# A change to a kernel

A Trainium2 kernel in raw Bass. Each change is traced through the code before it is run; then its result is given, and at the end why.

## The inputs

From the reference program:

~~~python
D_MODEL = 1024
BATCH = 1
SEQ = 256
DEPTH = 1
CTX_LEN = 256
GRID_W = 64
EPS = 1e-6
HG_HEADS = 4
HG_DK = 128
HG_DV = 128
HG_KDIM = HG_HEADS * HG_DK
HG_WIDTH = HG_HEADS * HG_DV
CHUNK = 32
HY_WIDTH = 512
HY_SHORT = 3
HY_EMB = 33
HY_FILTER_HIDDEN = 64
HY_FILTER_SCALE = 0.05
HY_DECAY_TARGET = 1e-2
HY_FAST_PCT = 0.3
HY_SLOW_PCT = 1.5
SPLIT_POINTS = (HG_KDIM, 2 * HG_KDIM, 3 * HG_KDIM, 3 * HG_KDIM + HG_WIDTH,
                3 * HG_KDIM + 2 * HG_WIDTH, 3 * HG_KDIM + 2 * HG_WIDTH + 3 * HY_WIDTH)
IN_WIDTH = 3 * HG_KDIM + 2 * HG_WIDTH + 3 * HY_WIDTH + 2 * D_MODEL
N_GROUPS = 4
EXPERTS_PER_GROUP = 8
TOP_K = 2
D_EXPERT = 512
F32 = jnp.float32
DEPTH_2 = 2
N_EVEN = (DEPTH_2 + 1) // 2
N_ODD = DEPTH_2 // 2
M_HEADS = 4
M_HEAD_DIM = D_MODEL // M_HEADS
M_WIDTH = M_HEADS * M_HEAD_DIM
M_CHUNK = 128
M_CONV = 3
P_WINDOWS = (2, 4, 8, 16)
P_GROUPS = len(P_WINDOWS)
P_GROUP_DIM = D_MODEL // P_GROUPS
P_WIDTH = P_GROUPS * P_GROUP_DIM
N_GATE = 4 * M_HEADS
def setup_inputs(seed=0):
    out = dict(first_inputs(seed))
    for name, value in second_inputs(seed + 1).items():
        if name != "x":
            out[name + "_2"] = value
    return out
def setup_inputs(seed=0):
    import zlib
    import numpy as np
    out = dict(_drawn_inputs(seed))
    spreads = {}
    factors = {'ctx': 7.865,
     'c_ctx': 8.0,
     'ada_b': 2.954,
     'norm1_g': 3.154,
     'hgrn_lb': 4.976,
     'hgrn_norm_g': 6.464,
     'hy_conv_b': 8.0,
     'hy_filt_b1': 3.851,
     'hy_filt_freq1': 5.291,
     'hy_filt_freq2': 6.272,
     'moe_router_g_b': 8.0,
     'moe_router_e_b': 4.723,
     'b_mod_2': 2.702,
     'g_pre_2': 3.625,
     'g_post_2': 6.809,
     'ab_mnorm_2': 8.0,
     'ab_pool_scale_2': 8.0,
     'c_sink_2': 64.0}
    for name, (base, spread) in spreads.items():
        noise = np.random.default_rng([zlib.crc32(name.encode()), seed]).standard_normal(out[name].shape)
        drawn = base * np.exp(spread * noise) if base else spread * noise
        out[name] = __import__('jax').numpy.asarray(drawn.astype(out[name].dtype))
    for name, factor in factors.items():
        out[name] = (out[name] * factor).astype(out[name].dtype)
    return out
~~~

## The kernel

This version passes the check below. Parts that the changes do not touch are left out, as marked.

~~~python
import functools
from contextlib import ExitStack
import numpy as np
import concourse.bass as bass
from concourse import mybir
F32 = mybir.dt.float32
I32 = mybir.dt.int32
ALU = mybir.AluOpType
ACT = mybir.ActivationFunctionType
AXX = mybir.AxisListType.X
P = 128
D = 1024
DT = D // P
T = 256
# ... lines 15 to 27 left out
POOLS = (2, 4, 8, 16)
# ... lines 29 to 40 left out
def shape_constants():
# ... lines 42 to 55 left out
    im_n = im.copy()
# ... lines 57 to 59 left out
    im_0 = im.copy()
    im_0[:, 0] = 0.0
    re_n = re[:, :P].copy()
# ... lines 63 to 65 left out
    bwd = fk[(n - np.arange(T)) % n].copy()
# ... lines 67 to 113 left out
def layout(inputs):
# ... lines 115 to 130 left out
    a["vecs"] = np.concatenate([cols(vectors[n]) for n, _ in _COLS], 1)
# ... lines 132 to 166 left out
    def take(self, *shape):
        n = int(np.prod(shape))
        n_even = n + n % 2
        assert self.at + n_even <= self.words, (self.at, n_even, self.words)
        flat = self.tensor[:, self.at:self.at + n]
        self.at += n_even
        if len(shape) == 1:
            return flat
        names = "abcdef"[:len(shape)]
        spec = f"p ({' '.join(names)}) -> p {' '.join(names)}"
        return flat.rearrange(spec, **{k: v for k, v in zip(names[1:], shape[1:])})
def bc(ap, shape):
    return ap.broadcast_to(shape)
def build(nc, d, out):
    ctx = ExitStack()
    with ctx:
        def sb(name, shape, dt=F32):
            return ctx.enter_context(nc.sbuf_tensor(name, shape, dt))
        def sem(name):
            return ctx.enter_context(nc.semaphore(name))
# ... lines 187 to 196 left out
        X = sb("X", [P, DT, T2])
# ... lines 198 to 207 left out
        WORK = 33300
        work = sb("work", [P, WORK])
        f_slot = [work[:, WORK - (3 + i) * SLOT // 2:WORK - (2 + i) * SLOT // 2] for i in range(4)]
        ar = Arena(work, WORK)
        bank = [ctx.enter_context(nc.psum_tensor(f"bank{i}", [P, 512], F32)) for i in range(8)]
# ... lines 213 to 216 left out
        early_slot = [work[:, WORK - (i + 1) * SLOT:WORK - i * SLOT] for i in range(N_EARLY)]
# ... lines 218 to 296 left out
        def chunk_wait(pe, c):
            _, s, turns, _ = chunks[c]
            pe.wait_ge(slot_filled[s], 16 * turns)
# ... lines 300 to 303 left out
        def load_chunk(sp, c):
            src, s, _, displaced = chunks[c]
# ... lines 306 to 356 left out
        def modulate_dve(dve, halves):
            rows = norm_rows_dve(dve)
            for k in range(DT):
                for j in halves:
# ... lines 361 to 363 left out
                    nc.vector.scalar_tensor_tensor(out=H[:, k, s], in0=X[:, k, s], scalar=coef[:, j, k:k + 1],
# ... lines 365 to 395 left out
        def loads_sync(sp, c):
            if c == 0:
                sp.dma_start(X[:, :, 0:T], d["x"]).then_inc(x_in, 16)
                sp.dma_start(pos, d["pos"]).then_inc(x_in, 16)
            elif c == 1:
                sp.dma_start(X[:, :, T:T2], d["ctx"]).then_inc(ctx_in, 16)
# ... lines 402 to 472 left out
        def mod_act(act, chain):
# ... lines 474 to 483 left out
            squares_act(act, X, H, slice(0, T2))
            def spectrum(m):
                act.wait_ge(k_mm, m + 1)
                nc.scalar.copy(hyk[:, m, :], bank[K_BANKS[m]][:])
# ... lines 488 to 497 left out
        def mod_dve(dve, chain):
# ... lines 499 to 520 left out
            nc.vector.tensor_tensor(X[:, :, 0:T], X[:, :, 0:T], pos, ALU.add).then_inc(x_ready, 1)
# ... lines 522 to 627 left out
        def in1_act(act, chain):
            for j in range(4):
                b = next_tile(act)
                nc.scalar.copy(qT[:, j, :], b[:, 0:T]).then_inc(proj_out, 1)
# ... lines 632 to 636 left out
            for t in range(4):
                b = next_tile(act)
                nc.scalar.copy(vN[:, t, :], b[:]).then_inc(proj_out, 1)
# ... lines 640 to 669 left out
        def ctx_rows(dr, t):
            n = 2 * (TT * dr + t)
            return X[:, n:n + 2, T:T2]
        def ctx_row_head(dr, t, h):
            return X[:, 2 * (TT * dr + t) + h // 2, T + (h % 2) * P:T + (h % 2 + 1) * P]
# ... lines 675 to 682 left out
        def gla_pe(pe):
# ... lines 684 to 688 left out
            def tiles(n):
                for _ in range(n):
                    next(fill)
            fill = (None for c in range(5, 12) for _ in project(c))
# ... lines 693 to 783 left out
            for _ in fill:
                pass
        def gla_act(act, chain):
            taken = [0]
            def tiles(n):
                for _ in range(n):
# ... lines 790 to 792 left out
                    if i < 8:
                        nc.scalar.copy(H[:, i, T:T2], b[:, 0:T]).then_inc(proj_out, 1)
                    elif i < 12:
                        if i == 8:
                            act.wait_ge(gq_done, 6)
                        nc.scalar.copy(x0_raw[:, i - 8, :], b[:, 0:T]).then_inc(proj_out, 1)
# ... lines 799 to 823 left out
            for n in range(4):
                act.wait_ge(ctxT_mm, n + 1)
                nc.scalar.copy(ctx_rows(n // TT, n % TT), bank[n][:].rearrange("p (a t) -> p a t", a=2)).then_inc(ctxT_out, 1)
# ... lines 827 to 830 left out
            for dr in range(2):
                ins = nc.scalar.copy(st_all[:, 0, dr, :, :].rearrange("p h v -> p (h v)"), bank[6 + dr][:])
            ins.then_inc(st_ready, 1)
            act.dma_start(X[:, :, T:T2], d["ctx_2"]).then_inc(ctx2_in, 16)
            for n in range(4):
                act.wait_ge(kdT_mm, n + 1)
                nc.scalar.copy(kd_rows[:, n // TT, n % TT, :], bank[6 + n % 2][:]).then_inc(kdT_out, 1)
# ... lines 838 to 841 left out
            for t in range(TT):
                act.wait_ge(uT_mm, t + 1)
                nc.scalar.copy(un[:, t, :], bank[U_BANKS[t]][:]).then_inc(uT_out, 1)
# ... lines 845 to 848 left out
            for m in range(4):
                act.wait_ge(u_mm, m + 1)
                nc.scalar.copy(uf[:, m, :], bank[U_BANKS[m]][:]).then_inc(u_out, 1)
# ... lines 852 to 854 left out
            squares_act(act, X, H, slice(T, T2))
# ... lines 856 to 989 left out
        def merge_act(act, chain):
# ... lines 991 to 993 left out
            for k in range(DT):
                act.wait_ge(x1_done, k + 1)
                nc.scalar.activation(H[:, k, 0:T], X[:, k, 0:T], ACT.Square).then_inc(sq_ready, 1)
            std_act(act, T)
        def merge_dve(dve, chain):
# ... lines 999 to 1012 left out
            for j in range(DT):
                dve.wait_ge(wo_mm, j + 1)
                nc.vector.scalar_tensor_tensor(out=X[:, j, 0:T], in0=bank[6 + j % 2][:, 0:T], scalar=mod1[:, 16 + j, 0:1],
                                               in1=X[:, j, 0:T], op0=ALU.mult, op1=ALU.add).then_inc(x1_done, 1)
            norm_inv_dve(dve, T)
        turns = {"pe_a": 0, "act_a": 0, "dve_a": 0, "pe_d": 0, "dve_d": 0, "raw_act": 0, "raw_dve": 0}
        wide_from = {}
        marks = {}
        A_NARROW, D_NARROW, A_WIDE, D_WIDE = (4, 5), (6, 7), (0, 1, 2, 3), (4, 5, 6, 7)
        a_mm, a_out, d_mm, d_out = sem("a_mm"), sem("a_out"), sem("d_mm"), sem("d_out")
        def turn_bank(key, narrow, wide):
            i = turns[key]
            turns[key] += 1
# ... lines 1026 to 1048 left out
        def a_seen(n=1):
            turns["dve_a"] += n
            return turns["dve_a"]
        def d_take(dve):
            b, i = turn_bank("dve_d", D_NARROW, D_WIDE)
            dve.wait_ge(d_mm, i + 1)
            return b
        def weave(a, b, na, nb):
            live = [(a, na), (b, nb)]
            while live:
                for g, n in tuple(live):
                    for _ in range(n):
# ... lines 1061 to 1096 left out
        NPOOL = len(POOLS)
# ... lines 1098 to 1105 left out
        class Mixer:
            def __init__(self, hf, wide):
# ... lines 1108 to 1112 left out
                self.qk = [ar.take(8, T) for _ in range(pairs)] * (2 // pairs)
                self.m_kv, self.m_kv_end = ar.mark() - 8 * T, ar.mark()
                self.va = [ar.take(TT, 2, MD + 1) for _ in range(pairs)] * (2 // pairs)
                m_hn = ar.mark()
                self.hn = [ar.take(TT, 2 * MD) for _ in range(pairs)] * (2 // pairs)
                self.kw = ar.take(2, TT, MD)
                self.m_kw_end = ar.mark()
# ... lines 1120 to 1131 left out
                self.pm = ar.take(NPOOL, 2, T)
                self.yp = ar.take(DT, T)
                if wide:
                    self.pool_w, self.pool_inv = ar.take(2 * NPOOL, MD), ar.take(NPOOL, T)
                    sil = ar.take(2, 512)
                    self.yo = self.qk[0]
                else:
                    assert ar.mark() <= end_raw
                    ar.to(top)
                    sil = self.pm.rearrange("p a b t -> p a (b t)")
                    self.yo = flat_tiles(self.pp, DT, T)
                self.sil = [sil[:, i, :] for i in range(2)]
                early = self.ym if wide else work[:, m_hn:m_hn + DT * T].rearrange("p (n t) -> p n t", t=T)
# ... lines 1145 to 1164 left out
        def w_done(m, n):
            if m.hf == 1:
                last_use[X_AT[n]] = (a_mm, turns["pe_a"])
        def f_src(i):
# ... lines 1169 to 1171 left out
            if i == F_POOL + 1:
                return f_slot[i % NF][:, 0:NPOOL * T].rearrange("p (g t) -> p g t", t=T), d["pool_inv"]
# ... lines 1174 to 1239 left out
        def mlstm_pe(pe, m, h):
# ... lines 1241 to 1259 left out
            kw_at = turns["pe_a"]
# ... lines 1261 to 1290 left out
        def pool_pe(pe, m):
# ... lines 1292 to 1297 left out
            for g in range(NPOOL):
                pe.wait_ge(pm_done, NPOOL * m.hf + g + 1)
                b = d_turn(pe)
                for j in range(2):
                    for k in range(2):
                        mm = nc.tensor.matmul(b[:, j * T:(j + 1) * T], w[:, 2 * g + k, j * P:(j + 1) * P], m.pm[:, g, k, :], start=(k == 0), stop=(k == 1), skip_group_check=True)
# ... lines 1304 to 1328 left out
        def tiles_act(act, m, n, take, split=True):
# ... lines 1330 to 1337 left out
        def raw_act(act, m, b, pair):
            i = turns["raw_act"]
            turns["raw_act"] += 1
# ... lines 1341 to 1343 left out
            nc.scalar.copy(m.raw[:, i % 2, :, 1:T + 1], b[:].rearrange("p (j t) -> p j t", j=2)).then_inc(a_out, 1)
        def va_act(act, m, hp):
            for t in range(TT):
# ... lines 1347 to 1352 left out
                nc.scalar.copy(m.va[hp][:, t, :, 0:MD], b[:].rearrange("p (h e) -> p h e", h=2)).then_inc(a_out, 1)
# ... lines 1354 to 1427 left out
        def pp_act(act, m, b, g):
            act.wait_ge(pads_ready, m.hf + 2)
            nc.scalar.copy(m.pp[:, 2 * g:2 * g + 2, LP:LP + T], b[:].rearrange("p (j t) -> p j t", j=2)).then_inc(a_out, 1)
# ... lines 1431 to 1440 left out
        def out_act(act, m):
            for r in range(4):
# ... lines 1443 to 1447 left out
                if r == 0 and m.hf == 0:
                    act.wait_ge(pm_done, NPOOL)
                halves = b[:].rearrange("p (j t) -> p j t", j=2)
                nc.scalar.activation(H[:, 2 * r:2 * r + 2, m.s], halves, ACT.Square).then_inc(sq_ready, 2)
                nc.scalar.copy(m.yo[:, 2 * r:2 * r + 2, :], halves).then_inc(a_out, 1)
# ... lines 1453 to 1457 left out
        def next_squares_act(act, m, ready, count):
            for k in range(DT):
                act.wait_ge(ready, count + k + 1)
                nc.scalar.activation(H[:, k, m.s], X[:, k, m.s], ACT.Square).then_inc(sq_ready, 1)
# ... lines 1462 to 1469 left out
        def conv_dve(dve, chain, m, c):
            i = turns["raw_dve"]
            turns["raw_dve"] += 1
# ... lines 1473 to 1527 left out
        def gate_cols_dve(dve, chain, m):
# ... lines 1529 to 1537 left out
            dve.wait_ge(d_out, turns["dve_d"])
# ... lines 1539 to 1621 left out
                for j in range(2):
                    n = 4 * hp + 2 * hl + j
                    nc.vector.tensor_scalar(m.ym[:, n, :], b[:, j * T:(j + 1) * T], vec("mng", n, n + 1), None, ALU.mult).then_inc(ym_done, 1)
                dve.wait_ge(ym_done, 8 * m.hf + 4 * hp + 2 * hl + 2)
                nc.vector.sem_inc(d_out, 1)
            yield
        def ones_dve(m):
            for va in m.va[:1 + m.hf]:
                nc.vector.memset(va[:, :, :, MD:MD + 1], 1.0)
            return nc.vector.memset(m.raw, 0.0)
        def pads_dve(m):
            nc.vector.memset(m.pone, 1.0)
            return nc.vector.memset(m.pp, 0.0)
        def pool_mean_dve(dve, chain, m, g, no):
            if m.hf == 0:
                dve.wait_ge(f_in[(F_POOL + 1) % NF], 16 * ((F_POOL + 1) // NF + 1))
                inv = f_slot[(F_POOL + 1) % NF][:, 0:NPOOL * T].rearrange("p (g t) -> p g t", t=T)
            else:
                dve.wait_ge(pool_in, 32)
                inv = m.pool_inv
            half = POOLS[g] // 2
            dve.wait_ge(a_out, no)
            dve.wait_ge(pads_ready, m.hf + 2)
            row = m.pp[:, 2 * g:2 * g + 2, :].rearrange("p k t -> p (k t)")
            chain.link(nc.vector.tensor_tensor_scan(m.pcum, m.pone, row, 0.0, ALU.mult, ALU.add))
            cu = m.pcum.rearrange("p (r t) -> p r t", t=ROWP)
            o = m.pm[:, g, :, :]
            chain.link(nc.vector.tensor_tensor(o, cu[:, :, LP + half - 1:LP + half - 1 + T], cu[:, :, LP - half - 1:LP - half - 1 + T], ALU.subtract))
            chain.link(nc.vector.tensor_tensor(o, o, bc(inv[:, g, :].unsqueeze(1), [P, 2, T]), ALU.mult))
            nc.vector.tensor_tensor(o, o, m.pp[:, 2 * g:2 * g + 2, LP:LP + T], ALU.subtract).then_inc(pm_done, 1)
        def pool_dve(dve, chain, m, c):
            for g in (2 * c, 2 * c + 1):
                pool_mean_dve(dve, chain, m, g, a_seen())
                yield
# ... lines 1656 to 1671 stand in the diff
                n = 2 * g + j
                ins = nc.vector.tensor_scalar(m.yp[:, n, :], b[:, j * T:(j + 1) * T], vec("psc", n, n + 1), None, ALU.mult)
            ins.then_inc(d_out, 1)
        def mixed_dve(dve, m):
            for g in range(NPOOL):
                mixed_group_dve(dve, m, g)
                yield
            marks["mixed", m.hf] = turns["dve_d"]
        def pg_dve(dve, m, c, split=True):
            for g in (2 * c, 2 * c + 1):
                if split:
                    yield
                dve.wait_ge(a_out, a_seen())
                dve.wait_ge(d_out, marks["mixed", m.hf])
                y = m.yp[:, 2 * g:2 * g + 2, :].rearrange("p j t -> p (j t)")
                nc.vector.tensor_tensor(y, y, m.sil[g % 2], ALU.mult).then_inc(yp_done, 1)
                yield
        def out_dve(dve, m):
            for r in range(4):
                yield
                yield
                yield
                a_seen()
                yield
        def post_dve2(dve, chain, m):
            L, V = chain.link, nc.vector
            norm_inv_turn(dve)
            L(V.tensor_tensor(gcoef[:, m.j, :], vec("gpost", 0, 8), mod2[:, 16:24, m.j], ALU.mult))
            yield
            rows = d_take(dve)
            scaled_to = {}
            for k in range(DT + 1):
                if k < DT:
                    V.scalar_tensor_tensor(out=m.yo[:, k, :], in0=m.yo[:, k, :], scalar=gcoef[:, m.j, k:k + 1], in1=rows[:, 0:T],
# ... lines 1706 to 1708 left out
                if k >= 1:
                    dve.wait_ge(chain.s, scaled_to[k - 1])
                    V.tensor_tensor(X[:, k - 1, m.s], X[:, k - 1, m.s], m.yo[:, k - 1, :], ALU.add).then_inc(x_new, 1)
            V.sem_inc(d_out, 1)
            yield
        def next_dve(dve, chain, m, g, mod, at_scale):
# ... lines 1715 to 1718 left out
            for k in range(DT):
                mod_use["dve"] += 1
                nc.vector.scalar_tensor_tensor(out=H[:, k, m.s], in0=X[:, k, m.s], scalar=coef[:, m.j, k:k + 1], in1=rows[:, 0:T],
# ... lines 1722 to 1729 left out
        acc = ar.take(TT, D)
# ... lines 1731 to 1747 left out
        el, eq8, key8, oh1, oh2, tm8 = (ar.take(TT, 8) for _ in range(6))
# ... lines 1749 to 1756 left out
        def router_pe(pe):
# ... lines 1758 to 1799 left out
            for _ in head:
                pass
        def router_act(act, chain):
# ... lines 1803 to 1807 left out
            for n in range(4):
                act.wait_ge(hrow_mm, n + 1)
                nc.scalar.copy(hrows[:, n // 2, (n % 2) * 512:(n % 2 + 1) * 512], bank[2 + n % 2][:]).then_inc(hrow_out, 1)
# ... lines 1811 to 1815 left out
            for _ in head:
                pass
        def router_dve(dve, chain):
# ... lines 1819 to 1822 left out
            ones_dve(mixers[0]).then_inc(pads_ready, 1)
# ... lines 1824 to 1861 left out
            V.tensor_scalar(ranked[both, :], slot_no[both, 0:NX], rank[both, :], None, ALU.is_equal).then_inc(lane_out, 1)
            dve.wait_ge(lane_mm, 2)
            L(V.tensor_copy(ids, bank[3][:, 0:NX]))
            L(V.tensor_scalar(last_col[:, 0:1], bank[3][:, NX:NX + 1], float(NX * CAP_WIDE + 1), None, ALU.is_ge))
            L(V.tensor_scalar(last_col[:, 1:2], bank[3][:, NX + N_WIDE:NX + N_WIDE + 1], float(NX * CAP_SLIM + 1), None, ALU.is_ge))
            V.tensor_tensor(over, last_col[:, 0:1], last_col[:, 1:2], ALU.max).then_inc(ids_out, 1)
            dve.wait_ge(rt_e, 2)
            L(V.tensor_reduce(r2[:, :, 0], ex4, AXX, ALU.add))
            L(V.tensor_scalar(r1, r3, 1.0, None, ALU.add))
            L(V.tensor_tensor(r2, r2, r1, ALU.mult))
            L(V.reciprocal(r2, r2))
            L(V.tensor_tensor(r3, r2, r3, ALU.mult))
            L(V.tensor_tensor(oh1, oh1, bc(r2, s8), ALU.mult))
            L(V.tensor_tensor(oh2, oh2, bc(r3, s8), ALU.mult))
            L(V.tensor_tensor(oh1, oh1, oh2, ALU.add))
            for g in range(NG):
                L(V.tensor_tensor(comb[:, :, g * NE:(g + 1) * NE], oh1, bc(oh4[:, :, g:g + 1], s8), ALU.mult))
            dve.wait_ge(place_mm, 2)
            L(V.tensor_tensor(by_expert[:, :, 0:NX], bank[0][:, 0:2 * NX].rearrange("p (t e) -> p t e", e=NX), member, ALU.mult))
            V.tensor_copy(by_expert[:, :, NX:2 * NX], comb).then_inc(lane_out, 1)
            dve.wait_ge(lane_mm, 3)
            V.tensor_copy(by_lane[both, :], bank[2][both, 0:T]).then_inc(lane_out, 1)
            dve.wait_ge(lane_mm, 4)
            L(V.tensor_scalar(place.rearrange("p t e -> p (t e)"), bank[0][:, 0:2 * NX], -1.0, None, ALU.add))
            L(V.tensor_copy(comb_s.rearrange("p t e -> p (t e)"), bank[1][:, 0:2 * NX]))
        ar.to(m_moe)
        moe_ring_free = sem("moe_ring_free")
        wg, wu, wd = d["moe_w_gate"], d["moe_w_up"], d["moe_w_down"]
        PASSES = [(N_WIDE + 4 * i, 4) for i in range((NX - N_WIDE) // 4)] + [(2 * i, 2) for i in range(N_WIDE // 2)]
        NPASS = len(PASSES)
        HALF = SLOT // 2
        NHALF, N_EXTRA = 9, 3
        NSTEP = 5
        gath = ar.take(DT, P)
# ... lines 1896 to 1904 stand in the diff
        half_slot = ring_half[4:6] + extra[0:1] + ring_half[0:4] + extra[1:3]
        step_in = [sem(f"step_in{i}") for i in range(NSTEP)]
        step_used = sem("step_used")
        load_at, filled_to = [], []
        for p, (_, experts) in enumerate(PASSES):
            for i in range(6):
                load_at.append(load_at[-1] + PASSES[(6 * p + i - 1) // 6][1] if load_at else 0)
                filled_to.append(16 * experts + (filled_to[-NSTEP] if len(filled_to) >= NSTEP else 0))
        gate_mm, up_mm, down_mm, silu_out, hid_out = sem("gate_mm"), sem("up_mm"), sem("down_mm"), sem("silu_out"), sem("hid_out")
# ... lines 1914 to 1920 stand in the diff
        def expert_src(w, e):
            s = w[e:e + 1] if isinstance(e, int) else w[bass.ds(e, 1), :, :]
            return s.rearrange("e p n -> p (e n)")
        def half_src(w, e, half):
            return w[bass.ds(e, 1), :, half * HALF:(half + 1) * HALF].rearrange("e p n -> p (e n)")
        def sparse_sync(sp):
            for p, (first, experts) in enumerate(PASSES):
                e = [sp.value_load(ids[0:1, first + i:first + i + 1], min_val=0, max_val=NX - 1) for i in range(experts)]
                for j, w in enumerate((wg, wu, wd)):
                    for half in range(2):
                        n = 6 * p + 2 * j + half
                        for i in range(experts):
                            at = load_at[n] + i
                            if at >= NHALF:
                                sp.wait_ge(step_used, step_of[at - NHALF] + 1)
                            sp.dma_start(half_slot[at % NHALF], half_src(w, e[i], half)).then_inc(step_in[n % NSTEP], 16)
        step_of = [n for n in range(6 * NPASS) for _ in range(PASSES[n // 6][1])]
        FILL_FOUR, FILL_TWO = (2, 2, 2, 2, 2, 2, 2, 1, 1), (0, 0, 0, 1, 0, 1, 0, 0, 0)
        def fill(body, p, i):
            for _ in range((FILL_FOUR if PASSES[p][1] == 4 else FILL_TWO)[i]):
                next(body, None)
        def start(body):
            for _ in range(4):
                next(body, None)
        def finish(body):
            for _ in body:
                pass
        def moe_sync(sp):
            sp.wait_ge(stage_done, 3 * 4)
            sp.wait_ge(ids_out, 1)
            v = sp.value_load(over[0:1, 0:1], min_val=0, max_val=1)
            with sp.If(v == 0):
                sparse_sync(sp)
            with sp.Else():
                sp.wait_ge(stage_done, 3 * 5)
                dense_sync(sp)
        def counts():
            return [dict(x) for x in (turns, norm_use, mod_use)]
        def set_back(to):
            for x, y in zip((turns, norm_use, mod_use), to):
# ... lines 1961 to 1981 left out
            with act.Else():
                dense_act(act)
                finish(body_act(act, chain))
            assert counts() == after and chain.n == n_after
        def moe_dve(dve, chain):
            v = dve.value_load(over[0:1, 0:1], min_val=0, max_val=1)
            at, n = counts(), chain.n
            with dve.If(v == 0):
                sparse_dve(dve, body_dve(dve, chain), chain)
            after, n_after = counts(), chain.n
            set_back(at)
            chain.n = n
            with dve.Else():
                dense_dve(dve, chain)
                finish(body_dve(dve, chain))
            assert counts() == after and chain.n == n_after
        def row_ids_dve(dve, chain):
            L = chain.link
            V = nc.vector
            shape = [P, TT, NX]
            rows = bc(lane_row.unsqueeze(1), shape)
            L(V.tensor_scalar(spot, place, 0.0, None, ALU.is_ge))
            L(V.tensor_tensor(spot_w, place, rows, ALU.add))
            L(V.tensor_scalar(spot_w, spot_w, 1.0, None, ALU.add))
            L(V.tensor_tensor(spot, spot, spot_w, ALU.mult))
            for j in range(2):
                L(V.tensor_reduce(row_of[:, j, :], spot, AXX, ALU.max))
                L(V.tensor_tensor(spot_w, spot, bc(row_of[:, j, :].unsqueeze(2), shape), ALU.is_equal))
                L(V.tensor_tensor(spot_w, spot_w, comb_s, ALU.mult))
                L(V.tensor_reduce(row_w[:, j, :], spot_w, AXX, ALU.add))
                if j == 0:
                    L(V.tensor_tensor(spot_w, spot, bc(row_of[:, j, :].unsqueeze(2), shape), ALU.is_lt))
                    L(V.tensor_tensor(spot, spot, spot_w, ALU.mult))
            L(V.tensor_scalar(row_of, row_of, -1.0, 0.0, ALU.add, ALU.max))
# ... lines 2016 to 2023 stand in the diff
                                            in_offset=bass.IndirectOffsetOnAxis(ap=row_id[:, j, t:t + 1], axis=0)).then_inc(rows_in, 16)
        def sparse_pe(pe, body):
            def gather(p):
                pe.wait_ge(pick_ready, p + 1)
                if p >= 2:
                    pe.wait_ge(py_out, 2 * p - 2)
                for k in range(DT):
                    for t in range(TT):
                        mm = nc.tensor.matmul(bank[2 + k // 4][:, (k % 4) * P:(k % 4 + 1) * P], hrows[:, t, k * P:(k + 1) * P], pick[:, t, :],
                                              start=(t == 0), stop=(t == 1), skip_group_check=True)
                    if k % 4 == 3:
                        mm.then_inc(gath_mm, 1)
            def project(p, b, n, at):
                experts = PASSES[p][1]
                w = P // experts
                for half in range(2):
                    pe.wait_ge(step_in[(n + half) % NSTEP], filled_to[n + half])
                    for k in range(4 * half, 4 * half + 4):
                        for e in range(experts):
                            rows = slice(e * w, (e + 1) * w)
                            mm = nc.tensor.matmul(bank[b][rows, :], gath[:, k, rows], half_slot[(load_at[n + half] + e) % NHALF][:, (k % 4) * 512:(k % 4 + 1) * 512],
                                                  start=(k == 0), stop=(k == DT - 1), skip_group_check=True)
                    mm.then_inc(step_used, 1)
                    if at + half < 3:
                        fill(body, p, at + half)
            def down(p, n):
                experts = PASSES[p][1]
                w = P // experts
                for half in range(2):
                    pe.wait_ge(step_in[(n + half) % NSTEP], filled_to[n + half])
                    for f in range(2 * half, 2 * half + 2):
                        for side in range(2):
                            for e in range(experts):
                                rows = slice(e * w, (e + 1) * w)
                                at = (f % 2) * D + side * 512
                                mm = nc.tensor.matmul(bank[2 + side][rows, :], phid_t[:, f, rows], half_slot[(load_at[n + half] + e) % NHALF][:, at:at + 512],
# ... lines 2060 to 2064 left out
            for p in range(NPASS):
# ... lines 2066 to 2068 left out
                if p < NPASS - 1:
                    gather(p + 1)
                fill(body, p, 3)
                pe.wait_ge(hid_out, p + 1)
                for f in range(4):
                    mm = nc.tensor.transpose(bank[0][:, f * P:(f + 1) * P], phid[:, f * P:(f + 1) * P], ident[:])
                mm.then_inc(phid_mm, 1)
                fill(body, p, 4)
                if p < NPASS - 1:
                    pe.wait_ge(gath_out, 2 * p + 4)
                pe.wait_ge(phid_t_out, p + 1)
                down(p, 6 * p + 4)
                fill(body, p, 7)
                fill(body, p, 8)
            finish(body)
        def sparse_act(act, body):
            def take_gathered(p):
                act.wait_ge(gath_mm, 2 * p + 1)
                nc.scalar.copy(gath[:, 0:4, :].rearrange("p k s -> p (k s)"), bank[2][:]).then_inc(gath_out, 1)
            take_gathered(0)
            start(body)
            for p in range(NPASS):
                fill(body, p, 0)
                act.wait_ge(step_used, 6 * p + 2)
                if p:
                    act.wait_ge(phid_mm, p)
                nc.scalar.activation(phid, bank[0][:], ACT.Silu).then_inc(silu_out, 1)
                fill(body, p, 1)
                fill(body, p, 2)
                if p < NPASS - 1:
                    act.wait_ge(step_used, 6 * p + 4)
                    take_gathered(p + 1)
                fill(body, p, 3)
                act.wait_ge(phid_mm, p + 1)
                nc.scalar.copy(phid_t.rearrange("p f s -> p (f s)"), bank[0][:]).then_inc(phid_t_out, 1)
# ... lines 2104 to 2115 stand in the diff
            act.wait_ge(rows_in, 16 * 4)
            for t in range(TT):
                nc.scalar.activation(acc[:, t, :], acc[:, t, :], ACT.Copy, scale=row_w[:, 0, t:t + 1]).then_inc(rows_scaled, 1)
        def sparse_dve(dve, body, chain):
            def take_gathered(p):
                dve.wait_ge(gath_mm, 2 * p + 2)
                nc.vector.tensor_copy(gath[:, 4:8, :].rearrange("p k s -> p (k s)"), bank[3][:]).then_inc(gath_out, 1)
            def slots(p, x):
                first, experts = PASSES[p]
                w = P // experts
                return x.rearrange("p t (e w) -> p t e w", e=experts), [P, TT, experts, w], first, experts, w
            def make_pick(p):
                o, shape, first, experts, w = slots(p, pick)
                nc.vector.tensor_tensor(o, bc(slot_no[:, 0:w].unsqueeze(1).unsqueeze(1), shape), bc(place[:, :, first:first + experts].unsqueeze(3), shape),
                                        ALU.is_equal).then_inc(pick_ready, 1)
            make_pick(0)
            take_gathered(0)
            make_pick(1)
            start(body)
            for p in range(NPASS):
                for i in (0, 1, 2):
                    fill(body, p, i)
                dve.wait_ge(step_used, 6 * p + 4)
                dve.wait_ge(silu_out, p + 1)
                nc.vector.tensor_tensor(phid, phid, bank[1][:], ALU.mult).then_inc(hid_out, 1)
                if p == NPASS - 1:
                    nc.vector.sem_inc(moe_ring_free, 1)
                else:
                    take_gathered(p + 1)
                fill(body, p, 3)
                if p < NPASS - 2:
                    make_pick(p + 2)
                if p == 0:
                    row_ids_dve(dve, chain)
                fill(body, p, 4)
                fill(body, p, 5)
# ... lines 2152 to 2160 stand in the diff
            finish(body)
            for t in range(TT):
                dve.wait_ge(rows_scaled, t + 1)
                nc.vector.scalar_tensor_tensor(out=acc[:, t, :], in0=hrows[:, t, :], scalar=row_w[:, 1, t:t + 1], in1=acc[:, t, :], op0=ALU.mult, op1=ALU.add)
        ar.to(m_moe)
        hid = ar.take(2, 4, T)
        sig = ar.take(2, 2, 512)
        ar.to(m_experts)
        mixers = [Mixer(0, False)]
# ... lines 2170 to 2176 stand in the diff
            yield from tiles_pe(pe, mixers[0], Q[0])
        def head_act(act):
            gate_in_act(act, mixers[0])
            for pair in range(2):
                b = a_take(act)
                if pair == 1:
                    f_next(act, mixers[0], F_AT[Q[0]])
                raw_act(act, mixers[0], b, pair)
                yield
        def body_pe(pe):
            m = mixers[0]
            yield from tiles_pe(pe, m, K[0])
            yield from rows_pe(pe, m, V[0])
            yield from gate_cols_pe(pe, m)
            for hp in range(2):
                if hp:
                    yield from tiles_pe(pe, m, Q[1])
                    yield from tiles_pe(pe, m, K[1])
                    yield from rows_pe(pe, m, V[1])
                yield from mlstm_pe(pe, m, 2 * hp)
                yield from mlstm_pe(pe, m, 2 * hp + 1)
                yield from rows_pe(pe, m, O[hp])
                yield from rows_pe(pe, m, Z[hp])
                yield from heads_pe(pe, m, hp)
            for c in range(2):
                yield from tiles_pe(pe, m, PU[c])
            yield
            yield from pool_pe(pe, m)
            for c in range(2):
                yield from tiles_pe(pe, m, PG[c])
            yield from out_pe(pe, m)
        def body_act(act, chain):
            m = mixers[0]
            gate_exp_act(act, chain, m)
# ... lines 2211 to 2225 left out
            for g in range(NPOOL + 1):
# ... lines 2227 to 2233 left out
        def body_dve(dve, chain):
            m = mixers[0]
# ... lines 2236 to 2253 left out
            for hp in range(2):
                if hp:
# ... lines 2256 to 2260 left out
                    for _ in range(4):
# ... lines 2262 to 2308 left out
                    t, half = n // 2, n % 2
                    acc_wait(n)
                    for f in range(4):
                        mm = nc.tensor.matmul(bank[4 + n][:], hid[:, buf, f, t * P:(t + 1) * P], ring[:, slot, f * 1024 + half * 512:f * 1024 + half * 512 + 512],
                                              start=(f == 0), stop=(f == 3))
                    mm.then_inc(down_mm, 1)
            s = [moe_slots[j % RING] for j in range(RING + 2)]
            def uses(j):
                return 16 * (j // RING + 1)
            filled(0, uses(0))
            narrow(s[0], 0, gate_mm)
            filled(1, uses(1))
            narrow(s[1], 2, up_mm)
            def expert(e, first_time, buf):
                filled(2, e * 16 + (uses(2) - 16))
                pe.wait_ge(silu_out, e * 2)
                narrow(s[2], 0, gate_mm)
                filled(3, e * 16 + (uses(3) - 16))
                pe.wait_ge(hid_out, e * 2)
                down(s[3], 1 - buf, (lambda n: None) if first_time else (lambda n: pe.wait_ge(acc_out, e * 4 + (n + 1 - 8))))
                filled(4, e * 16 + (uses(4) - 16))
                narrow(s[4], 2, up_mm)
            expert(1, True, 1)
            with pe.Fori(2, NX, 2) as e:
                expert(e, False, 0)
                expert(e + 1, False, 1)
            filled(n_moe - 1, uses(n_moe - 1))
            pe.wait_ge(hid_out, 2 * NX)
            down(moe_slots[(n_moe - 1) % RING], (NX - 1) % 2, lambda n: pe.wait_ge(acc_out, 4 * NX + n + 1 - 8))
        def dense_act(act):
            def expert(e, buf, first_time):
                for b in range(2):
                    act.wait_ge(gate_mm, e * 2 + (b + 1))
                    if not first_time:
# ... lines 2343 to 2349 stand in the diff
                expert(e, 0, False)
                expert(e + 1, 1, False)
        def dense_dve(dve, chain):
            def hidden(e, buf):
                for b in range(2):
                    dve.wait_ge(silu_out, e * 2 + (b + 1))
                    dve.wait_ge(up_mm, e * 2 + (b + 1))
                    nc.vector.tensor_tensor(hid[:, buf, :, :].rearrange("p f t -> p (f t)")[:, b * 512:(b + 1) * 512], sig[:, buf, b, :],
                                            bank[2 + b][:], ALU.mult).then_inc(hid_out, 1)
            def gather(e, guard):
                for n in range(4):
                    t, half = n // 2, n % 2
                    dve.wait_ge(down_mm, e * 4 + (n + 1))
                    if guard:
                        dve.wait_ge(acc_out, e * 4 + (n + 1 - 4))
                    a = acc[:, t, half * 512:(half + 1) * 512]
                    col = comb[:, t, bass.ds(e, 1)] if not isinstance(e, int) else comb[:, t, e:e + 1]
                    nc.vector.scalar_tensor_tensor(out=a, in0=bank[4 + n][:], scalar=col, in1=a, op0=ALU.mult, op1=ALU.add).then_inc(acc_out, 1)
            row_ids_dve(dve, chain)
            dve.wait_ge(rows_in, 16 * 4)
            nc.vector.memset(acc, 0.0).then_inc(acc_clear, 1)
            dve.wait_ge(acc_clear, 1)
            hidden(0, 0)
            gather(0, False)
            hidden(1, 1)
            with dve.Fori(1, NX - 1, 2) as e:
                gather(e, True)
                hidden(e + 1, 0)
                gather(e + 1, True)
                hidden(e + 2, 1)
            gather(NX - 1, True)
            nc.vector.sem_inc(moe_ring_free, 2)
        accT_mm, accT_out = sem("accT_mm"), sem("accT_out")
        std2_in = sem("std2_in")
# ... lines 2384 to 2389 left out
        def last1_pe(pe):
            for j in range(DT):
                if j >= 4:
                    pe.wait_ge(accT_out, x_at[j - 4])
                for t in range(TT):
                    mm = nc.tensor.transpose(bank[j % 4][:, t * P:(t + 1) * P], acc[:, t, j * P:(j + 1) * P], ident[:])
# ... lines 2396 to 2410 left out
        def last1_act(act):
            for k in range(DT):
                act.wait_ge(accT_out, x_at[k])
                nc.scalar.activation(H[:, k, 0:T], X[:, k, 0:T], ACT.Square).then_inc(sq_ready, 1)
# ... lines 2415 to 2422 left out
        def last1_dve(dve, chain):
            L, V = chain.link, nc.vector
            def weighted(k):
                dve.wait_ge(accT_out, x_at[k])
                V.scalar_tensor_tensor(out=weighted_sq[:, k, :], in0=X[:, k, 0:T], scalar=gcoef[:, 0, k:k + 1], in1=X[:, k, 0:T],
# ... lines 2428 to 2431 left out
            for j in range(DT):
                dve.wait_ge(accT_mm, j + 1)
                V.scalar_tensor_tensor(out=X[:, j, 0:T], in0=bank[j % 4][:, 0:T], scalar=mod1[:, 40 + j, 0:1],
                                       in1=X[:, j, 0:T], op0=ALU.mult, op1=ALU.add).then_inc(accT_out, 1)
# ... lines 2436 to 2449 left out
            for k in range(DT):
                mod_use["dve"] += 1
                V.scalar_tensor_tensor(out=H[:, k, 0:T], in0=X[:, k, 0:T], scalar=coef[:, 0, k:k + 1], in1=H_ROWS[:, 0:T],
# ... lines 2453 to 2455 left out
            for k in range(DT):
                ins = V.scalar_tensor_tensor(out=X[:, k, 0:T], in0=X[:, k, 0:T], scalar=vec("fng", k, k + 1), in1=X_ROWS[:, 0:T],
# ... lines 2458 to 2460 left out
        yo = ar.take(DT, T)
# ... lines 2462 to 2467 left out
        m_att_end = mixers[1].m_kv
# ... lines 2469 to 2472 left out
        assert ar.mark() <= mixers[1].m_kv_end
# ... lines 2474 to 2493 left out
        def keys_ctx_act(act):
            b = a_take(act)
            nc.scalar.copy(ak[:, :, T:T2], b[:].rearrange("p (n t) -> p n t", n=2)).then_inc(a_out, 1)
        def values_ctx_act(act):
            b = a_take(act)
            nc.scalar.copy(av[:, 2:4, :], b[:].rearrange("p (t n) -> p t n", t=TT)).then_inc(a_out, 1)
        def step_on(body, n):
            for _ in range(n):
# ... lines 2502 to 2505 left out
        def mix_pe(pe):
            m = mixers[1]
            wide_from.update(pe_a=turns["pe_a"], pe_d=turns["pe_d"])
            last1_pe(pe)
            gates_pe(pe, m)
            queries, values, context = tiles_pe(pe, m, Q[0]), rows_pe(pe, m, V[0]), mixers[0]
# ... lines 2512 to 2538 left out
            for _ in range(2):
                for _ in norm_steps_pe(pe, m):
                    next(kv)
        def mix_act(act, chain):
            m = mixers[1]
            wide_from.update(act_a=turns["act_a"])
# ... lines 2545 to 2549 left out
            queries, values, context = tiles_act(act, m, Q[0], raw_act), va_act(act, m, 0), mixers[0]
# ... lines 2551 to 2576 left out
        def mix_dve(dve, chain):
            m = mixers[1]
            wide_from.update(dve_d=turns["dve_d"])
# ... lines 2580 to 2582 left out
            post = post_dve2(dve, chain, mixers[0])
            after = next_dve(dve, chain, mixers[0], vec("gpre", 8, 16), mod2, 32)
# ... lines 2585 to 2614 left out
        def post_dve(dve, chain, layer, both, at_out):
# ... lines 2616 to 2623 left out
            for k in range(DT + 1):
                if k < DT:
                    for j in range(1 + both):
                        s = slice(j * T, (j + 1) * T)
                        V.scalar_tensor_tensor(out=yo[:, k, s], in0=yo[:, k, s], scalar=gcoef[:, j, k:k + 1], in1=rows[:, s],
# ... lines 2629 to 2631 left out
                if k >= 1:
                    dve.wait_ge(chain.s, scaled_to[k - 1])
                    V.tensor_tensor(X[:, k - 1, 0:n], X[:, k - 1, 0:n], yo[:, k - 1, 0:n], ALU.add).then_inc(x_new, 1)
# ... lines 2635 to 2673 left out
        def in3_act(act, chain):
# ... lines 2675 to 2678 left out
            for n in range(2):
                b = next_tile(act)
                nc.scalar.copy(ak[:, n, 0:T], b[:, 0:T]).then_inc(proj_out, 1)
            for t in range(TT):
                b = next_tile(act)
                nc.scalar.copy(av[:, t, :], b[:, 0:256]).then_inc(proj_out, 1)
# ... lines 2685 to 2714 left out
        def att_pe(pe):
            for w in range(NW + 3):
                if w < NW:
                    i, t, m, _ = duo(w)
# ... lines 2719 to 2737 left out
                if w >= 3:
                    v = w - 3
                    i, t, m, _ = duo(v)
# ... lines 2741 to 2749 left out
        def att_act(act, chain):
            for w in range(NW + 2):
# ... lines 2752 to 2760 left out
                if w >= 2:
# ... lines 2762 to 2764 left out
                    for a in range(2):
                        act.wait_ge(pT_mm, 2 * v + a + 1)
                        nc.scalar.copy(pT[:, v % 2, a, :, :].rearrange("p s t -> p (s t)"), bank[4 + a][:]).then_inc(pT_out, 1)
# ... lines 2768 to 2799 left out
        def out3_act(act, chain):
            for n in range(DT):
                b = next_tile(act)
                nc.scalar.activation(H[:, n, 0:T], b[:, 0:T], ACT.Square).then_inc(sq_ready, 1)
                nc.scalar.copy(yo[:, n, 0:T], b[:, 0:T]).then_inc(proj_out, 1)
# ... lines 2805 to 2813 left out
        def _(act):
            chain = Chain(act, act_step)
            loads_act(act)
            for n, (_, f, _) in enumerate(RUN):
# ... lines 2818 to 2821 left out
        def _(dve):
            chain = Chain(dve, dve_step)
            for n, (_, _, f) in enumerate(RUN):
# ... lines 2825 to 2828 left out
        def _(pe):
            for n, (f, _, _) in enumerate(RUN):
# ... lines 2831 to 2834 left out
        def _(pool):
            rows_pool(pool)
        @block.sync
        def _(sp):
# ... lines 2839 to 2846 left out
            for k in range(DT):
                sp.wait_ge(x_new, 2 * DT + k + 1)
                sp.dma_start(out[:, k, :], X[:, k, 0:T]).then_inc(out_done, 16)
# ... lines 2850 to 2862 left out
~~~

## The check

Each version is built for the chip and then run in the instruction-level simulator with its race detector on. The run must end, and the outputs must be finite and agree with the reference within bounds. A version can fail by a data race, a semaphore race, a deadlock, NaN or inf, wrong values, a read of memory that it has not written, or a refusal by the build. The simulator fills memory that was never written with NaN and refuses most reads of bytes that still belong to an earlier tile.

## Change 1, to the kernel above

~~~diff
--- before.py
+++ after.py
@@ -1656,16 +1656,17 @@
         def pool_late_dve(dve, chain, m):
             no = turns["dve_a"]
             a_seen(NPOOL)
-            for _ in range(8):
+            for _ in range(4):
                 yield
             for g in range(NPOOL):
                 pool_mean_dve(dve, chain, m, g, no + g + 1)
-                if g:
-                    mixed_group_dve(dve, m, g - 1)
-                yield
-            mixed_group_dve(dve, m, NPOOL - 1)
-            marks["mixed", m.hf] = turns["dve_d"]
-            yield
+                yield
+            yield
+            for g in range(NPOOL):
+                mixed_group_dve(dve, m, g)
+                if g == NPOOL - 1:
+                    marks["mixed", m.hf] = turns["dve_d"]
+                yield
         def mixed_group_dve(dve, m, g):
             b = d_take(dve)
             for j in range(2):
@@ -1896,9 +1897,9 @@
         pick = ar.take(TT, P)
         spot = ar.take(TT, NX)
         spot_w = ar.take(TT, NX)
-        phid = ar.take(512)
-        phid_t = ar.take(4, P)
-        py = acc
+        py = acc[:, 0, :]
+        phid = acc[:, 1, 0:512]
+        phid_t = acc[:, 1, 512:1024].rearrange("p (f s) -> p f s", s=P)
         m_experts = ar.mark()
         extra = [work[:, WORK - n * HALF:WORK - (n - 1) * HALF] for n in (2, 1, NF + N_EXTRA)]
         ring_half = [ring[:, s, i * HALF:(i + 1) * HALF] for s in moe_slots for i in range(2)]
@@ -1914,7 +1915,7 @@
         gath_mm, phid_mm = sem("gath_mm"), sem("phid_mm")
         gath_out, phid_t_out, py_out = sem("gath_out"), sem("phid_t_out"), sem("py_out")
         pick_ready = sem("pick_ready")
-        rows_stored = [sem(f"rows_stored{i}") for i in range(2)]
+        rows_stored = sem("rows_stored")
         row_id_out, rows_in, rows_scaled = sem("row_id_out"), sem("rows_in"), sem("rows_scaled")
         expert_rows = nc.dram_tensor("expert_rows", (NPASS * P, D), F32).ap()
         token_rows = (acc, hrows)
@@ -2016,8 +2017,7 @@
             V.tensor_scalar(row_id, row_of, float(NPASS * P - 1), None, ALU.min).then_inc(row_id_out, 1)
         def rows_pool(pool):
             pool.wait_ge(row_id_out, 1)
-            for i in range(2):
-                pool.wait_ge(rows_stored[i], 16 * (NPASS // 2))
+            pool.wait_ge(rows_stored, 16 * NPASS)
             for t in range(TT):
                 for j in range(2):
                     pool.indirect_dma_start(out=token_rows[j][:, t, :], out_offset=None, in_=expert_rows,
@@ -2104,12 +2104,12 @@
                 fill(body, p, 4)
                 fill(body, p, 5)
                 act.wait_ge(step_used, 6 * p + 6)
-                if p >= 2:
-                    act.wait_ge(rows_stored[p % 2], 16 * (p // 2))
-                nc.scalar.copy(py[:, p % 2, 0:512], bank[2][:]).then_inc(py_out, 1)
+                if p:
+                    act.wait_ge(rows_stored, 16 * p)
+                nc.scalar.copy(py[:, 0:512], bank[2][:]).then_inc(py_out, 1)
                 fill(body, p, 6)
                 act.wait_ge(py_out, 2 * p + 2)
-                act.dma_start(expert_rows[p * P:(p + 1) * P, :], py[:, p % 2, :]).then_inc(rows_stored[p % 2], 16)
+                act.dma_start(expert_rows[p * P:(p + 1) * P, :], py).then_inc(rows_stored, 16)
                 for i in (7, 8):
                     fill(body, p, i)
             finish(body)
@@ -2152,9 +2152,9 @@
                 dve.wait_ge(step_used, 6 * p + 6)
                 if p == NPASS - 1:
                     nc.vector.sem_inc(moe_ring_free, 1)
-                if p >= 2:
-                    dve.wait_ge(rows_stored[p % 2], 16 * (p // 2))
-                nc.vector.tensor_copy(py[:, p % 2, 512:1024], bank[3][:]).then_inc(py_out, 1)
+                if p:
+                    dve.wait_ge(rows_stored, 16 * p)
+                nc.vector.tensor_copy(py[:, 512:1024], bank[3][:]).then_inc(py_out, 1)
                 fill(body, p, 6)
                 for i in (7, 8):
                     fill(body, p, i)
@@ -2170,7 +2170,7 @@
         assert ar.at <= WORK - (N_EXTRA + NF) * HALF, ar.at - WORK + (N_EXTRA + NF) * HALF
         ar.to(m_cst)
         mixers.append(Mixer(1, True))
-        mixers[0].yo = work[:, mixers[1].m_kw_end - DT * T:mixers[1].m_kw_end].rearrange("p (n t) -> p n t", t=T)
+        mixers[0].yo = mixers[0].pm.rearrange("p a b t -> p (a b) t")
         def head_pe(pe):
             gates_pe(pe, mixers[0])
             yield
@@ -2343,7 +2343,7 @@
                         act.wait_ge(hid_out, e * 2 + (b + 1 - 4))
                     nc.scalar.activation(sig[:, buf, b, :], bank[b][:], ACT.Silu).then_inc(silu_out, 1)
             for p in range(NPASS):
-                act.dma_start(expert_rows[p * P:(p + 1) * P, :], X[:, 0:2, :].rearrange("p k t -> p (k t)")).then_inc(rows_stored[p % 2], 16)
+                act.dma_start(expert_rows[p * P:(p + 1) * P, :], X[:, 0:2, :].rearrange("p k t -> p (k t)")).then_inc(rows_stored, 16)
             expert(0, 0, True)
             expert(1, 1, True)
             with act.Fori(2, NX, 2) as e:
~~~

### Trace

1. Hunks in order.
 - `pool_late_dve`: four leading yields instead of eight. All four `pool_mean_dve` calls run first, then one empty step, then four `mixed_group_dve` calls. Touches `pm`, `yp`, the D banks and `marks`.
 - Allocation: `phid` (512 words) and `phid_t` (512 words) move into `acc[:, 1, :]`, `py` becomes `acc[:, 0, :]`, and `m_experts` drops by 1024 words.
 - `rows_stored`: a list of two semaphores becomes one, and `rows_pool` waits once.
 - `sparse_act` and `sparse_dve`: `py` has a single buffer, with waits `16 * p` for `p` above 0.
 - `mixers[0].yo` becomes a view of `mixers[0].pm`.
 - `dense_act`: every store increments the single semaphore.

2. Shapes. `acc = ar.take(TT, D)` is [P, 2, 1024] fp32. `acc[:, 1, 512:1024]` rearranged with s=128 gives [P, 4, 128], matching `phid_t[:, f, rows]`. `py` is [P, 1024], matching `expert_rows[p * P:(p + 1) * P, :]`. The copy `phid_t.rearrange("p f s -> p (f s)")` merges a contiguous 512. `pm` is [P, 4, 2, 256], so `"p a b t -> p (a b) t"` gives [P, 8, 256], matching `yo[:, 2 * r:2 * r + 2, :]`. All are fp32 SBUF operands on ACT, DVE or PE, which are legal.

3. Single `py`: can a refill overtake the store?
 - p=0: no wait; ACT writes 0:512, DVE writes 512:1024, and `py_out` reaches 2. ACT waits for 2 and stores, so `rows_stored` goes to 16.
 - p=1: both engines wait for 16 before writing, and the store then brings 32.
 - Last pass: both wait `16 * (NPASS - 1)`.

 Store p is issued only after `py_out` 2p+2, which needs both copies of pass p, and both copies follow the wait for store p-1. One DMA at most is in flight on this semaphore, so the DMA warning in the Trainium skill about two transfers sharing a semaphore does not apply here. Each wait is met by exactly one set of increments.

4. Does the new wait deadlock ACT or DVE? Store p-1 was issued earlier on ACT's own stream, and it needed DVE's copy of p-1, which precedes DVE's wait of pass p. PE's `gather(p + 1)` waits `py_out` 2p, that is, passes 0 to p-1; those copies need only older stores. Nothing circles.

5. `phid` in `acc[:, 1, 0:512]`. ACT writes the Silu after `phid_mm` p, so the transposes of pass p-1 have finished reading. DVE multiplies after `silu_out`, and PE transposes after `hid_out`. Then ACT writes `phid_t` after `phid_mm` p+1; its old readers are pass p-1's down matmuls. ACT waited `step_used` 6(p-1)+6 in the previous pass, so those readers are done. `py` and the two hidden buffers occupy disjoint columns.

6. Does anything else use `acc` in those passes? The gather into `token_rows[0]` writes both halves. `rows_pool` waits `rows_stored` for `16 * NPASS`. The last store follows `step_used` 6(NPASS-1)+6, so PE has finished with `phid_t`; with the earlier transposes, all `phid` reads are finished too. The final store's completion also ends the reads of `py`. `acc` is scaled only after `rows_in` 64. The printed alias users of `acc[:, 1]` are therefore ordered. Initial router use of `acc` is not shown.

7. Dense branch, semaphore. NPASS stores increment one semaphore and the only wait is for the full `16 * NPASS`, which partial sums cannot meet. `acc` is cleared after `rows_in`.

8. Dense branch, space. From `m_moe`, `gath` 1024, `pick` 256, `spot` 64 and `spot_w` 64 (with 32 experts) give `m_experts` at 1408 instead of 2432. `hid` and `sig` cover 0 to 4096. If nothing is taken in the omitted lines of `Mixer.__init__`, `qk` is 1408 to 3456 and `va` starts at 3456, so `sig` would overwrite the ones that `ones_dve(mixers[0])` put there. On the same assumption `va` previously started at 4480. On that assumption this is a hazard of the overflow branch, but it needs `over` to be 1. The thresholds and router counts are not shown, and the branch is the fallback for overfull slots. It stays a risk, not a certainty.

9. `pool_late_dve` step count. Old: 8 + 4 + 1 = 13 yields. New: 4 + 4 + 1 + 4 = 13. `mixed_group_dve` for g=0 to 3 fell in steps 9 to 12 and still does; means move from steps 8 to 11 to steps 4 to 7. `marks` is set after the fourth `d_take`, with the same `turns["dve_d"]`.

10. Do earlier means deadlock? Mean g waits `a_out` for `no + g + 1`, an ACT copy of a PU tile. PE issues every PU tile before `pool_pe`, so no mean needs a pool matmul. `pg_dve` spends two steps per group under `split`, which suggests eight PU steps; then group 3's tile ends in step 7, the step of mean 3. The ACT loop is left out, so its exact step is open. `pool_pe` with two narrow D banks issues g=0 and g=1, and at g=2 needs `d_out` from `mixed_group_dve` 0. DVE reaches that without waiting for g=2. No cycle is printed.

11. Is `pm` free when `yo` is written? In the narrow mixer, `sil` also lies in `pm[:, 0:2]`. The output tile contracts over all of `yp`, and `yp_done` rises only after DVE has read `m.sil`, so an output tile reaching ACT should follow those reads; `out_pe`'s own wait is left out. The pool matmuls precede it in PE order, and the Trainium skill says matmuls start and complete in program order. `act.wait_ge(pm_done, NPOOL)` at `r == 0` closes the DVE writes. Each `yo` element is written before `post_dve2` reads it.

12. Does `mixers[1]` overwrite this `yo` while `post_dve2` still reads it? The old place lay in `mixers[1]`'s `hn` tail and `kw`. The new place depends on `m_cst` and omitted takes, so no address can be formed. The end assertion only gains room from a base 1024 words lower, so no space refusal arises.

13. Weighing. The sparse path closes throughout. Remaining exposure, in the order met, is the hidden ACT step of the pool stage, the dense overlay if taken, and `yo` against `mixers[1]`. The riskiest new access is ACT's `yo` write into `pm`; the `pm_done` wait together with PE order closes it inside the body. The forecast is a pass, with the later lifetime of `yo` as the main doubt.

Verdict before the run: it passes the check (chance of passing: 74 in 100).

### Result

The version passed the check.

## Why change 1 passed

A near version failed with a data race:

~~~text
RaceCondition: Single-core race (core 0)
WRITE(work) without proper synchronization with prior op READ(work) which is PE instruction #3295, but this WRITE is only synchronized with PE instructions through #3286.
Prior Instruction I-9023 :  PE Matmult wait:S[yp_done]>=4 out=[dt.float32@bank4_set:[[512, 128], [1, 256]]] in=[dt.float32@work_set+15298:[[33300, 128], [1, 256]], dt.float32@work_set+25108:[[33300, 128], [1, 128]]] start_tensor_calc=True stop_tensor_calc=False tile_size=(128, 128) tile_position=(0, 0) 
Current Instruction I-753 : ACT TensorCopy out=[dt.float32@work_set+14884:[[33300, 128], [1, 512]]] in=[dt.float32@bank5_set:[[512, 128], [1, 512]]]  update:S[a_out]++1
~~~

From that version to this one:

~~~diff
--- before.py
+++ after.py
@@ -2171,5 +2171,5 @@
         ar.to(m_cst)
         mixers.append(Mixer(1, True))
-        mixers[0].yo = work[:, mixers[1].m_kw_end - DT * T:mixers[1].m_kw_end].rearrange("p (n t) -> p n t", t=T)
+        mixers[0].yo = mixers[0].pm.rearrange("p a b t -> p (a b) t")
         def head_pe(pe):
             gates_pe(pe, mixers[0])
~~~

The riskiest place is `mixers[0].yo`, written by `out_act` while PE may still read `m.yp` for other output tiles. The line that keeps it right is `mixers[0].yo = mixers[0].pm.rearrange("p a b t -> p (a b) t")`. `self.pm` and `self.yp` are consecutive takes of one arena, so they are disjoint.

The near version kept `yo` at `mixers[1].m_kw_end - DT * T`. Its ACT copy from bank5 writes words 14884 to 15395 of `work`. PE #3295 reads 15298 to 15553, so 98 words overlap, and ACT was ordered only through PE #3286. The wait on `yp_done` marks the reader as likely an output matmul on `yp`.

Taking `phid` and `phid_t` out of the arena lowers `mixers[0]` by 1024 words, while `mixers[1]` starts at `m_cst`. Before that, the same `yp` tile likely lay at 16322, clear of that copy; this distance likely protected the kernel before the change.

In `pm`, `act.wait_ge(pm_done, NPOOL)` covers DVE's writes. Pool matmuls precede the output tiles, and the Trainium skill's TensorE page says matmuls complete in program order. Reads of `sil` end before `yp_done` reaches 4.

The deciding rule, from the message: a write must be synchronized with earlier reads of the same bytes.

On a chip. No chip run of this version is shown, and a pass in the simulator leaves that open.

The trace in hindsight. Step 11 decided it: `yo` in `pm` is safe behind `pm_done`, PE order and `yp_done`. It never asked whether `yo` meets `yp`, likely the pair the near version raced on, so the cause was reached only in part.



Step 10's PU step count was a guess over a left-out ACT loop; step 11 leaned on `out_pe`, and step 12 on omitted addresses. The pass settles, for the simulated path, the pool order and the later life of `yo`.

Step 8's overlay of `sig` on `va` stays open in the passing version: lines of `Mixer.__init__` are left out, and no run shows the dense branch taken (not run).

To carry over. When an allocation shrinks and a mixer's buffers slide down, recheck every view placed at another mixer's marks against the buffers that moved, especially those PE still reads while ACT writes the view.
